# Two-layer trunk with spatial gating, latent attention and squared-ReLU feed-forward blocks

A Trainium2 kernel in Tile, and a series of changes to it. Each change is traced through the code, then its result is given.

The kernel transposes the input into feature-major blocks and multiplies in float32r, with the operands of most products split into a high and a low part and three passes taken. Large products follow a seven-product two-by-two block scheme: `resident` builds seven operand sets `X`, and `pair_block` and `down` combine weight pieces into PSUM banks that hold running sums. TensorE multiplies and transposes, VectorE and ScalarE split, scale and evacuate, GpSimd combines weight blocks, and DRAM scratch such as `g_d`, `y_d` and `o_d` carries results between stages. Most SBUF tiles come from rings whose tiles share a tag (`act`, `wp`, `wrp`, `stp`, `t2p`), and a slot returns once the last accessor of its tile is done. The scheduler derives all semaphores from the accesses to tiles, so data dependences and slot releases order the work.

## The inputs

The reference program's inputs, by name, type and shape:

~~~text
x: float32 [1, 1024, 1024]
positions: int32 [1, 1024]
norm_mix_g: float32 [2, 1024]
norm_mlp_g: float32 [2, 1024]
a_w_in: float32 [1, 1024, 4096]
a_ln_v_g: float32 [1, 2048]
a_ln_v_b: float32 [1, 2048]
a_w_s: float32 [1, 8, 128, 128]
a_b_s: float32 [1, 8, 128]
a_w_out: float32 [1, 2048, 1024]
b_w_q_a: float32 [1, 1024, 384]
b_q_norm_g: float32 [1, 384]
b_w_q_b: float32 [1, 384, 1536]
b_w_o: float32 [1, 1024, 1024]
kv_src_norm_g: float32 [1024]
kv_w_a: float32 [1024, 320]
kv_a_norm_g: float32 [256]
kv_w_b: float32 [256, 2048]
mlp_w1: float32 [2, 1024, 4096]
mlp_w2: float32 [2, 4096, 1024]
final_norm_g: float32 [1024]
~~~

## The kernel

This version passes the check below.

~~~python
import math
from contextlib import ExitStack
import concourse.bass as bass
import concourse.tile as tile
from concourse import mybir
from concourse.masks import make_identity
from concourse._compat import with_exitstack
F32 = mybir.dt.float32
F32R = mybir.dt.float32r
I32 = mybir.dt.int32
BF16 = mybir.dt.bfloat16
AF = mybir.ActivationFunctionType
ALU = mybir.AluOpType
AX = mybir.AxisListType
PSUM = bass.MemoryType.PSUM
DRAM = bass.MemoryType.DRAM
P = 128
S = 1024
D = 1024
NT = S // P
NK = D // P
GATE = 2 * D
GROUPS = 8
BLK = 128
H = 8
DN = 128
DR = 64
DV = 128
QL = 384
KVL = 256
DFF = 4 * D
EPS = 1e-6
THETA = 10000.0
CHUNK = 64
NEG = -3.0e38
N_SLOT = 31
N_W = 6
N_WR = 4
N_ST = 4
N_T2 = 7
def _inv_2pi_pieces(n):
    import numpy as np
    from fractions import Fraction
    pi = Fraction(314159265358979323846264338327950288419716939937510, 10 ** 50)
    rest = 1 / (2 * pi)
    out = []
    for _ in range(n):
        e = math.floor(math.log2(abs(float(rest))))
        q = Fraction(2) ** (e - 11)
        v = round(rest / q) * q
        out.append(float(v))
        rest -= v
    return out
@with_exitstack
def trunk_kernel(ctx: ExitStack, tc: tile.TileContext, ins, out):
    nc = tc.nc
    cpool = ctx.enter_context(tc.tile_pool(name="cpool", bufs=1))
    act = ctx.enter_context(tc.tile_pool(name="act", bufs=N_SLOT))
    wp = ctx.enter_context(tc.tile_pool(name="wp", bufs=N_W))
    wrp = ctx.enter_context(tc.tile_pool(name="wrp", bufs=N_WR))
    stp = ctx.enter_context(tc.tile_pool(name="stp", bufs=N_ST))
    t2p = ctx.enter_context(tc.tile_pool(name="t2p", bufs=N_T2))
    dpool = ctx.enter_context(tc.tile_pool(name="dpool", bufs=1, space=DRAM))
    pup = ctx.enter_context(tc.tile_pool(name="pup", bufs=2, space=PSUM))
    psp = ctx.enter_context(tc.tile_pool(name="psp", bufs=4, space=PSUM))
    uid = [0]
    def nm(s):
        uid[0] += 1
        return f"{s}{uid[0]}"
    def slot(shape, dt, name):
        return act.tile(shape, dt, tag="s", name=nm(name))
    def wslot(shape, dt, name):
        return wp.tile(shape, dt, tag="w", name=nm(name))
    def t2(shape, name, dt=F32):
        return t2p.tile(shape, dt, tag="t2", name=nm(name))
    def pu(name):
        return pup.tile([P, 2, 512], F32, tag="pu", name=nm(name))
    def ps(name):
        return psp.tile([P, 512], F32, tag="ps", name=nm(name))
    def flat(ap):
        return ap.rearrange("p a b -> p (a b)")
    tmp = t2([P, 2, P], "tmp0")
    make_identity(nc, tmp[:, 0])
    identr = cpool.tile([P, P], F32R, name="identr")
    nc.vector.tensor_copy(identr, tmp[:, 0])
    nc.vector.memset(tmp[:, 1], 1.0)
    onesr = cpool.tile([P, P], F32R, name="onesr")
    nc.vector.tensor_copy(onesr, tmp[:, 1])
    ident = identr.bitcast(F32)
    ones = onesr.bitcast(F32)
    xin = ins["x"].rearrange("o (t p) d -> (o t) p d", p=P)
    xt = []
    for t in range(4):
        xx = slot([P, D], F32, "x")
        nc.sync.dma_start(xx, xin[t])
        xt.append(xx)
    rows = [
        ("mix0", ins["norm_mix_g"][0], 8), ("mix1", ins["norm_mix_g"][1], 8),
        ("mlp0", ins["norm_mlp_g"][0], 8), ("mlp1", ins["norm_mlp_g"][1], 8),
        ("lng", ins["a_ln_v_g"][0], 16), ("lnb", ins["a_ln_v_b"][0], 16),
        ("final", ins["final_norm_g"], 8), ("src", ins["kv_src_norm_g"], 8),
        ("qn", ins["b_q_norm_g"][0], 3), ("kvn", ins["kv_a_norm_g"], 2),
    ]
    nrow = sum(n for _, _, n in rows)
    grow = t2([nrow, P], "grow")
    gcol = {}
    r0 = 0
    for name, ap, n in rows:
        nc.scalar.dma_start(grow[r0:r0 + n, :], ap.rearrange("(r p) -> r p", p=P))
        gcol[name] = r0
        r0 += n
    gT = cpool.tile([P, nrow], F32, name="gT")
    gps = ps("gps")
    nc.tensor.transpose(gps[:, :nrow], grow, ident[:nrow, :nrow])
    nc.vector.tensor_copy(gT, gps[:, :nrow])
    def gain(name, k):
        c = gcol[name] + k
        return gT[:, c:c + 1]
    def rsqrt(dst, src, mult, n):
        xx = cpool.tile([P, 8], F32, tag="rs_x", bufs=2, name=nm("rsx"))[:, :n]
        ii = cpool.tile([P, 8], I32, tag="rs_i", bufs=2, name=nm("rsi"))[:, :n]
        aa = cpool.tile([P, 8], F32, tag="rs_a", bufs=2, name=nm("rsa"))[:, :n]
        yy = cpool.tile([P, 8], F32, tag="rs_y", bufs=2, name=nm("rsy"))[:, :n]
        nc.vector.tensor_scalar(xx, src, mult, EPS, op0=ALU.mult, op1=ALU.add)
        nc.vector.tensor_scalar(ii, xx.bitcast(I32), 1, None, op0=ALU.logical_shift_right)
        nc.vector.tensor_scalar(yy.bitcast(I32), ii, -1.0, float(0x5F3759DF), op0=ALU.mult, op1=ALU.add)
        for it in range(4):
            nc.vector.scalar_tensor_tensor(aa, yy, -0.5, xx, op0=ALU.mult, op1=ALU.mult)
            nc.vector.tensor_tensor(aa, aa, yy, op=ALU.mult)
            nc.vector.scalar_tensor_tensor(dst if it == 3 else yy, aa, 1.5, yy, op0=ALU.add, op1=ALU.mult)
    def tok_sums(ssq, j, name):
        p = ps(name)
        for t in range(4):
            nc.tensor.matmul(p[:, t:t + 1], lhsT=ssq[:, (4 * j + t) * P:(4 * j + t + 1) * P], rhs=ones[:, 0:1],
                             start=True, stop=True)
        return p[:, 0:4]
    def bcast_rows(dst, col, j):
        pp = ps("bcp")
        for t in range(4):
            dg = cpool.tile([P, P], F32, tag="dg", bufs=2, name=nm("dg"))
            nc.vector.tensor_scalar(dg, ident, col[:, 4 * j + t:4 * j + t + 1], None, op0=ALU.mult)
            nc.tensor.matmul(pp[:, t * P:(t + 1) * P], lhsT=ones, rhs=dg, start=True, stop=True)
        nc.vector.tensor_copy(dst[:, j * 512:(j + 1) * 512], pp)
    def split(hi, lo, src):
        nc.scalar.copy(hi, src)
        nc.vector.tensor_tensor(lo, src, hi.bitcast(F32), op=ALU.subtract)
    def split_gain(hi, lo, src, g):
        nc.scalar.mul(hi, src, g)
        nc.vector.scalar_tensor_tensor(lo, src, g, hi.bitcast(F32), op0=ALU.mult, op1=ALU.subtract)
    PASSES = ((0, 0), (0, 1), (1, 0))
    def quarter(raw):
        q = []
        for p in range(4):
            x = slot([P, 2, 512], F32R, "xq")
            split(x[:, 0], x[:, 1], raw[p // 2][:, p % 2])
            q.append(x)
        return q
    def tsum(dst, a, b, op):
        for x, y, z in zip(dst, a, b):
            nc.vector.tensor_tensor(flat(x), flat(y), flat(z), op=op)
    def w_piece(src):
        w = wslot([P, 2, 4, P], F32R, "w")
        split(w[:, 0], w[:, 1], src)
        return w
    def prod(o, w, xq, first):
        for p in range(4):
            for ip, (wi, xi) in enumerate(PASSES):
                nc.tensor.matmul(o, lhsT=w[:, wi, p, :], rhs=xq[p][:, xi, :],
                                 start=first and p == 0 and ip == 0, stop=p == 3 and ip == 2,
                                 skip_group_check=True)
    def load_rows(src, k_par, csl, pool=None):
        shape = [P, 4, csl.stop - csl.start]
        r = slot(shape, F32, "wr") if pool == "s" else wrp.tile(shape, F32, tag="wr", name=nm("wr"))
        nc.sync.dma_start(r, src[k_par][:, :, csl])
        return r
    def by_parity(w):
        return w.rearrange("(p i q) c -> i q p c", i=2, q=P)
    def resident(raw, flip):
        B = {(a, b): raw[(a ^ flip, b ^ flip)] for a in range(2) for b in range(2)}
        X = {1: quarter(B[0, 0])}
        tsum(B[0, 0], B[0, 1], B[0, 0], ALU.subtract)
        X[5] = quarter(B[0, 0])
        tsum(B[0, 0], B[1, 1], B[0, 0], ALU.subtract)
        X[6] = quarter(B[0, 0])
        X[3] = quarter(B[1, 1])
        tsum(B[0, 1], B[1, 1], B[0, 1], ALU.subtract)
        X[7] = quarter(B[0, 1])
        X[2] = quarter(B[1, 0])
        tsum(B[0, 0], B[1, 0], B[0, 0], ALU.subtract)
        X[4] = quarter(B[0, 0])
        return X
    def pair_block(X, R, finish):
        lo, hi = slice(0, P), slice(P, 2 * P)
        ac = pu("ac")
        a, c = ac[:, 0], ac[:, 1]
        A11, A21, A12, A22 = R[0][:, :, lo], R[0][:, :, hi], R[1][:, :, lo], R[1][:, :, hi]
        w1 = w_piece(A11)
        S1 = stp.tile([P, 4, P], F32, tag="st", name=nm("S1"))
        nc.gpsimd.tensor_tensor(S1, A21, A22, op=ALU.add)
        S2 = stp.tile([P, 4, P], F32, tag="st", name=nm("S2"))
        nc.gpsimd.tensor_tensor(S2, S1, A11, op=ALU.subtract)
        nc.gpsimd.tensor_tensor(A21, A11, A21, op=ALU.subtract)
        prod(a, w1, X[1], True)
        o11 = t2([P, 512], "o11")
        nc.scalar.copy(o11, a)
        prod(c, w_piece(S1), X[5], True)
        o22 = t2([P, 512], "o22")
        nc.scalar.copy(o22, c)
        w6 = w_piece(S2)
        nc.gpsimd.tensor_tensor(S2, A12, S2, op=ALU.subtract)
        prod(a, w6, X[6], False)
        o12 = t2([P, 512], "o12")
        nc.scalar.copy(o12, a)
        prod(c, w_piece(S2), X[3], False)
        nc.vector.tensor_tensor(o12, c, o12, op=ALU.add)
        finish(0, 1, o12, False)
        prod(a, w_piece(A21), X[7], False)
        nc.vector.tensor_tensor(o22, a, o22, op=ALU.add)
        finish(1, 1, o22, False)
        b = ps("b")
        prod(b, w_piece(A12), X[2], True)
        nc.vector.tensor_tensor(o11, b, o11, op=ALU.add)
        finish(0, 0, o11, False)
        prod(a, w_piece(A22), X[4], False)
        finish(1, 0, a, True)
    def scratch(n, name):
        return dpool.tile([n, 2, 2, 2, P, 2, 512], F32, name=name)
    h_d = [scratch(1, f"h_d{i}")[0] for i in range(4)]
    y_d = [scratch(4, f"y_d{i}") for i in range(2)]
    g_d = scratch(2, "g_d")
    o_d = scratch(1, "o_d")
    NF = DR // 2
    cosT = cpool.tile([P, NT, NF], F32, name="cosT")
    sinT = cpool.tile([P, NT, NF], F32, name="sinT")
    def rope_tables():
        import numpy as np
        pos = t2([NT, 2, P], "pos")
        pos_i = pos[:, 0].bitcast(I32)
        nc.sync.dma_start(pos_i, ins["positions"].rearrange("o (t p) -> (o t) p", p=P))
        nc.vector.tensor_copy(pos[:, 1], pos_i)
        pps = ps("pps")
        nc.tensor.transpose(pps[:, :NT], pos[:, 1], ident[:NT, :NT])
        posT = cpool.tile([P, NT], F32, name="posT")
        nc.vector.tensor_copy(posT, pps[:, :NT])
        invf = (THETA ** (-np.arange(0, DR, 2) / float(DR))).astype(np.float32)
        fr = slot([P, 4, NT * NF], F32, "rope_f")
        it = t2([P, 2, NT * NF], "rope_i", I32)
        rr = t2([P, NT * NF], "rope_r", F32R)
        ang, lo, acc, f = (fr[:, i] for i in range(4))
        invt = cpool.tile([P, NF], F32, name="invt")
        for j in range(NF):
            nc.gpsimd.memset(invt[:, j:j + 1], float(invf[j]))
        for t in range(NT):
            nc.vector.tensor_scalar(ang[:, t * NF:(t + 1) * NF], invt, posT[:, t:t + 1], None, op0=ALU.mult)
        nc.vector.tensor_copy(rr, ang)
        hi = rr.bitcast(F32)
        nc.vector.tensor_tensor(lo, ang, hi, op=ALU.subtract)
        pieces = _inv_2pi_pieces(5)
        first = True
        for a, ps_ in ((hi, pieces[:5]), (lo, pieces[:4])):
            for c in ps_:
                nc.vector.tensor_scalar(it[:, 0], a, c, None, op0=ALU.mult)
                nc.vector.scalar_tensor_tensor(acc if first else f, a, c, it[:, 0], op0=ALU.mult, op1=ALU.subtract)
                if not first:
                    nc.vector.tensor_tensor(acc, acc, f, op=ALU.add)
                first = False
        nc.vector.tensor_copy(it[:, 0], acc)
        nc.vector.tensor_tensor(acc, acc, it[:, 0], op=ALU.subtract)
        def wrap(u):
            nc.vector.scalar_tensor_tensor(u, u, 0.5, u, op0=ALU.is_gt, op1=ALU.subtract)
            nc.vector.scalar_tensor_tensor(u, u, 0.5, u, op0=ALU.is_gt, op1=ALU.subtract)
        wrap(acc)
        nc.vector.tensor_scalar(f, acc, 0.25, None, op0=ALU.add)
        wrap(f)
        nc.scalar.activation(flat(sinT), acc, AF.Sin, scale=2.0 * math.pi)
        nc.scalar.activation(flat(cosT), f, AF.Sin, scale=2.0 * math.pi)
    def rope(dst, src, t0, nt, nh):
        c = cosT[:, t0:t0 + nt, :].unsqueeze(2).broadcast_to([P, nt, nh, NF])
        s = sinT[:, t0:t0 + nt, :].unsqueeze(2).broadcast_to([P, nt, nh, NF])
        x1, x2 = src[:, :, :, 0:NF], src[:, :, :, NF:DR]
        for (p1, p2, op, d) in ((x1, x2, ALU.subtract, dst[:, :, :, 0:NF]), (x2, x1, ALU.add, dst[:, :, :, NF:DR])):
            tt = t2([P, 2, nt, nh, NF], "rt")
            nc.vector.tensor_tensor(tt[:, 0], p1, c, op=ALU.mult)
            nc.vector.tensor_tensor(tt[:, 1], p2, s, op=ALU.mult)
            nc.vector.tensor_tensor(d, tt[:, 0], tt[:, 1], op=op)
    ssx = cpool.tile([P, NT], F32, name="ssx")
    rx = cpool.tile([P, NT], F32, name="rx")
    rbc = cpool.tile([P, S], F32, tag="rbc", name="rbc_u")
    raw0 = {}
    for j in range(2):
        if j == 1:
            xt = []
            for t in range(4, NT):
                xx = slot([P, D], F32, "x")
                nc.sync.dma_start(xx, xin[t])
                xt.append(xx)
        for i in range(2):
            raw0[i, j] = [slot([P, 2, 512], F32, "xr") for _ in range(2)]
            for pp in range(2):
                hr = slot([P, 2, 512], F32, "hr")
                for p2 in range(2):
                    k = 2 * (2 * pp + p2) + i
                    pt = ps("xtp")
                    for t in range(4):
                        nc.tensor.transpose(pt[:, t * P:(t + 1) * P], xt[t][:, k * P:(k + 1) * P], ident)
                    nc.scalar.mul(raw0[i, j][pp][:, p2], pt, gain("mix0", k))
                    nc.vector.tensor_copy(hr[:, p2], pt)
                nc.scalar.dma_start(h_d[0][i, j, pp], hr)
        for t in range(4):
            junk = t2([P, D], "junk", BF16)
            nc.scalar.activation(junk, xt[t], AF.Square, accum_out=ssx[:, 4 * j + t:4 * j + t + 1])
        rsqrt(rx[:, 4 * j:4 * j + 4], ssx[:, 4 * j:4 * j + 4], 1.0 / D, 4)
        bcast_rows(rbc, rx, j)
    X0 = resident(raw0, 0)
    w_in = by_parity(ins["a_w_in"][0])
    v_d = dpool.tile([GROUPS, 2, P, 4, 256], F32, name="v_d")
    stats = cpool.tile([P, NT, GROUPS, 6], F32, name="stats")
    for g2 in range(GROUPS // 2):
        c0 = GATE + g2 * 512
        R = {(m, a): load_rows(w_in, a, slice(c0 + m * 256, c0 + (m + 1) * 256))
             for a, m in ((0, 0), (1, 0), (0, 1), (1, 1))}
        def tok_prod(o, src, xq, first):
            w = [wslot([P, 4, 256], F32R, "wv") for _ in range(2)]
            split(w[0], w[1], src)
            for t in range(4):
                oo = o[t // 2][:, (t % 2) * 256:(t % 2 + 1) * 256]
                for p in range(4):
                    for ip, (wi, xi) in enumerate(((0, 0), (1, 0), (0, 1))):
                        nc.tensor.matmul(oo, lhsT=xq[p][:, xi, t * P:(t + 1) * P], rhs=w[wi][:, p, :],
                                         start=first and t % 2 == 0 and p == 0 and ip == 0,
                                         stop=p == 3 and ip == 2, skip_group_check=True)
        def bank(ap):
            return ap.rearrange("p (a b) -> p a b", b=256)
        def v_out(V, m, j, psum=None):
            for t in range(4):
                src = V[:, t, :] if psum is None else psum[t // 2][:, (t % 2) * 256:(t % 2 + 1) * 256]
                nc.scalar.activation(V[:, t, :], src, AF.Gelu, scale=rx[:, 4 * j + t:4 * j + t + 1])
                nc.vector.bn_stats(stats[:, 4 * j + t, 2 * g2 + m, :], V[:, t, :])
            nc.scalar.dma_start(v_d[2 * g2 + m, j], V)
        at = pu("va")
        a = [at[:, 0], at[:, 1]]
        tok_prod(a, R[0, 0], X0[1], True)
        V11 = slot([P, 4, 256], F32, "V")
        for q in range(2):
            nc.scalar.copy(V11[:, 2 * q:2 * q + 2], bank(a[q]))
        b = [ps("vb") for _ in range(2)]
        tok_prod(b, R[0, 1], X0[2], True)
        for q in range(2):
            nc.vector.tensor_tensor(V11[:, 2 * q:2 * q + 2], bank(b[q]), V11[:, 2 * q:2 * q + 2], op=ALU.add)
        v_out(V11, 0, 0)
        S1 = wslot([P, 4, 256], F32, "vS1")
        nc.gpsimd.tensor_tensor(S1, R[1, 0], R[1, 1], op=ALU.add)
        c = [ps("vc") for _ in range(2)]
        tok_prod(c, S1, X0[5], True)
        V22 = slot([P, 4, 256], F32, "V")
        for q in range(2):
            nc.scalar.copy(V22[:, 2 * q:2 * q + 2], bank(c[q]))
        nc.gpsimd.tensor_tensor(S1, S1, R[0, 0], op=ALU.subtract)
        tok_prod(a, S1, X0[6], False)
        V12 = slot([P, 4, 256], F32, "V")
        for q in range(2):
            nc.scalar.copy(V12[:, 2 * q:2 * q + 2], bank(a[q]))
        nc.gpsimd.tensor_tensor(R[0, 0], R[0, 0], R[1, 0], op=ALU.subtract)
        tok_prod(a, R[0, 0], X0[7], False)
        for q in range(2):
            nc.vector.tensor_tensor(V22[:, 2 * q:2 * q + 2], bank(a[q]), V22[:, 2 * q:2 * q + 2], op=ALU.add)
        v_out(V22, 1, 1)
        tok_prod(a, R[1, 1], X0[4], False)
        v_out(slot([P, 4, 256], F32, "V"), 1, 0, a)
        nc.gpsimd.tensor_tensor(S1, R[0, 1], S1, op=ALU.subtract)
        tok_prod(c, S1, X0[3], False)
        for q in range(2):
            nc.vector.tensor_tensor(V12[:, 2 * q:2 * q + 2], bank(c[q]), V12[:, 2 * q:2 * q + 2], op=ALU.add)
        v_out(V12, 0, 1)
    mv = cpool.tile([P, NT, 2], F32, name="mv")
    for t in range(NT):
        nc.vector.bn_aggr(mv[:, t, :], stats[:, t].rearrange("p g s -> p (g s)"))
    rstd = cpool.tile([P, NT], F32, name="rstd")
    rsqrt(rstd, mv[:, :, 1], 1.0, NT)
    def spatial(g):
        wsb = cpool.tile([P, 2, P], F32, tag="wsb", bufs=2, name=nm("wsb"))
        nc.sync.dma_start(wsb[:, 0], ins["a_w_s"][0, g])
        nc.sync.dma_start(wsb[:, 1], ins["a_b_s"][0, g:g + 1].broadcast_to([P, BLK]))
        nc.vector.memset(wsb[0:CHUNK, 0, CHUNK:BLK], 0.0)
        wps = ps("wsp")
        nc.tensor.transpose(wps[:, 0:P], wsb[:, 0], ident)
        wsT = cpool.tile([P, 2, P], F32R, tag="wsT", bufs=2, name=nm("wsT"))
        split(wsT[:, 0], wsT[:, 1], wps[:, 0:P])
        for part in range(2):
            nc.tensor.matmul(wps[:, P:2 * P], lhsT=onesr, rhs=wsT[:, part], start=part == 0, stop=part == 1)
        B2 = cpool.tile([P, 2, P], F32, tag="B2", bufs=2, name=nm("B2"))
        for m in range(2):
            nc.vector.scalar_tensor_tensor(B2[:, m, :], wps[:, P:2 * P], gain("lnb", 2 * g + m), wsb[:, 1],
                                           op0=ALU.mult, op1=ALU.add)
        return wsT, B2
    spat = [spatial(0)]
    for g in range(GROUPS):
        R = [load_rows(w_in, a, slice(g * 256, (g + 1) * 256)) for a in range(2)]
        wsT, B2 = spat.pop(0)
        if g + 1 < GROUPS:
            spat.append(spatial(g + 1))
        V = []
        for j in range(2):
            v = slot([P, 4, 256], F32, "V")
            nc.sync.dma_start(v, v_d[g, j])
            for t in range(4):
                nc.vector.tensor_scalar(v[:, t, :], v[:, t, :], mv[:, 4 * j + t, 0:1], rstd[:, 4 * j + t:4 * j + t + 1],
                                        op0=ALU.subtract, op1=ALU.mult)
            V.append(v)
        def gate(m, j, u, in_psum):
            sl = slice(j * 512, (j + 1) * 512)
            if in_psum:
                src, u = u, t2([P, 512], "u")
                nc.vector.tensor_tensor(u, src, rbc[:, sl], op=ALU.mult)
            else:
                nc.vector.tensor_tensor(u, u, rbc[:, sl], op=ALU.mult)
            nc.scalar.activation(u, u, AF.Gelu)
            vh = wslot([P, 2, 4, P], F32R, "vh")
            split(vh[:, 0], vh[:, 1], V[j][:, :, m * P:(m + 1) * P])
            pv = ps("svp")
            for t in range(4):
                for ip, (vi, wi) in enumerate(PASSES):
                    nc.tensor.matmul(pv[:, t * P:(t + 1) * P], lhsT=vh[:, vi, t, :], rhs=wsT[:, wi, :],
                                     start=ip == 0, stop=ip == 2)
            sv = t2([P, 4, P], "sv")
            nc.vector.scalar_tensor_tensor(
                sv, pv.rearrange("p (a b) -> p a b", b=P), gain("lng", 2 * g + m),
                B2[:, m, :].unsqueeze(1).broadcast_to([P, 4, P]), op0=ALU.mult, op1=ALU.add)
            nc.gpsimd.tensor_tensor(u, u, flat(sv), op=ALU.mult)
            nc.scalar.dma_start(g_d[g // 4, m, j, g % 4 // 2][:, g % 2], u)
        pair_block(X0, R, gate)
    def down(y, nch, wsrc, hprev, hnext, scale_bc, after):
        acc = {(i, j): [slot([P, 2, 512], F32, "acc") for _ in range(2)] for i in range(2) for j in range(2)}
        def fin(i, j, p):
            x = acc[i, j][p // 2][:, p % 2]
            if scale_bc is not None:
                nc.vector.tensor_tensor(x, x, scale_bc[:, j * 512:(j + 1) * 512], op=ALU.mult)
            hn = t2([P, 512], "hn")
            nc.sync.dma_start(hn, hprev[i, j, p // 2][:, p % 2])
            nc.vector.tensor_tensor(hn, hn, x, op=ALU.add)
            if hnext is not None:
                nc.scalar.dma_start(hnext[i, j, p // 2][:, p % 2], hn)
            after(i, j, p, hn, x)
        for ch in range(nch):
            wk = by_parity(wsrc[ch * 1024:(ch + 1) * 1024])
            B, R = {}, []
            def loadB(i, j):
                B[i, j] = []
                for pp in range(2):
                    r = slot([P, 2, 512], F32, "yr")
                    nc.sync.dma_start(r, y[ch, i, j, pp])
                    B[i, j].append(r)
            loadB(0, 0)
            R.append([load_rows(wk, a, slice(0, 256)) for a in range(2)])
            loadB(1, 0)
            for m in range(1, 4):
                R.append([load_rows(wk, a, slice(m * 256, (m + 1) * 256), "s" if m >= 2 else None) for a in range(2)])
            loadB(0, 1)
            loadB(1, 1)
            lo, hi = slice(0, P), slice(P, 2 * P)
            at = [pu("da") for _ in range(2)]
            a = [at[m // 2][:, m % 2] for m in range(4)]
            def put(i, j, m, src, last):
                x = acc[i, j][m // 2][:, m % 2]
                if ch == 0 and (i, j, m) not in seen:
                    nc.scalar.copy(x, src)
                    seen.add((i, j, m))
                else:
                    nc.vector.tensor_tensor(x, src, x, op=ALU.add)
                if last and ch == nch - 1:
                    fin(i, j, m)
            if ch == 0:
                seen = set()
            xq = quarter(B[0, 0])
            for m in range(4):
                prod(a[m], w_piece(R[m][0][:, :, lo]), xq, True)
                put(0, 0, m, a[m], False)
            xq = quarter(B[1, 0])
            for m in range(4):
                b = ps("db")
                prod(b, w_piece(R[m][1][:, :, lo]), xq, True)
                put(0, 0, m, b, True)
            tsum(B[0, 0], B[0, 1], B[0, 0], ALU.subtract)
            xq = quarter(B[0, 0])
            for m in range(4):
                A11, A21, A12, A22 = R[m][0][:, :, lo], R[m][0][:, :, hi], R[m][1][:, :, lo], R[m][1][:, :, hi]
                S1 = stp.tile([P, 4, P], F32, tag="st", name=nm("S1"))
                nc.gpsimd.tensor_tensor(S1, A21, A22, op=ALU.add)
                nc.gpsimd.tensor_tensor(A21, A11, A21, op=ALU.subtract)
                nc.gpsimd.tensor_tensor(A11, S1, A11, op=ALU.subtract)
                nc.gpsimd.tensor_tensor(A12, A12, A11, op=ALU.subtract)
                c = ps("dc")
                prod(c, w_piece(S1), xq, True)
                put(1, 1, m, c, False)
                put(0, 1, m, c, False)
            tsum(B[0, 0], B[1, 1], B[0, 0], ALU.subtract)
            xq = quarter(B[0, 0])
            for m in range(4):
                prod(a[m], w_piece(R[m][0][:, :, lo]), xq, False)
                put(0, 1, m, a[m], False)
            tsum(B[0, 1], B[1, 1], B[0, 1], ALU.subtract)
            xq = quarter(B[0, 1])
            for m in range(4):
                prod(a[m], w_piece(R[m][0][:, :, hi]), xq, False)
                put(1, 1, m, a[m], True)
            tsum(B[1, 0], B[1, 0], B[0, 0], ALU.subtract)
            xq = quarter(B[1, 0])
            for m in range(4):
                prod(a[m], w_piece(R[m][1][:, :, hi]), xq, False)
                put(1, 0, m, a[m], True)
            xq = quarter(B[1, 1])
            for m in range(4):
                c = ps("dc")
                prod(c, w_piece(R[m][1][:, :, lo]), xq, True)
                put(0, 1, m, c, True)
        return acc
    def squares(ssq, i, j, p, hn):
        sl = slice(j * 512, (j + 1) * 512)
        if (i, p) == (0, 0):
            nc.scalar.activation(ssq[:, sl], hn, AF.Square)
        else:
            sq = t2([P, 512], "sq")
            nc.scalar.activation(sq, hn, AF.Square)
            nc.gpsimd.tensor_tensor(ssq[:, sl], ssq[:, sl], sq, op=ALU.add)
    def collector(gname):
        ssq = cpool.tile([P, S], F32, tag="ssq", name=nm("ssq"))
        order = {}
        def after(i, j, p, hn, x):
            if gname is None:
                nc.scalar.copy(x, hn)
            else:
                nc.scalar.mul(x, hn, gain(gname, 2 * p + i))
            first = order.setdefault(j, (i, p))
            squares(ssq, *((0, j, 0) if first == (i, p) else (1, j, 1)), hn)
        return ssq, after
    ssq1, after1 = collector("mlp0")
    raw1 = down(g_d, 2, ins["a_w_out"][0], h_d[0], h_d[1], None, after1)
    def mlp(l, raw, ssq, hprev, hnext, after):
        w1 = by_parity(ins["mlp_w1"][l])
        X = resident(raw, 1)
        rb = None
        for f in range(DFF // 256):
            R = [load_rows(w1, a ^ 1, slice(f * 256, (f + 1) * 256)) for a in range(2)]
            def relu2(m, b, z, in_psum):
                j = b ^ 1
                if in_psum:
                    src, z = z, t2([P, 512], "y")
                    nc.scalar.activation(z, src, AF.Relu)
                    nc.scalar.activation(z, z, AF.Square)
                else:
                    nc.vector.scalar_tensor_tensor(z, z, 0.0, z, op0=ALU.max, op1=ALU.mult)
                nc.scalar.dma_start(y_d[l][f // 4, m, j, f % 4 // 2][:, f % 2], z)
            pair_block(X, R, relu2)
            if f == 0:
                r2 = cpool.tile([P, NT], F32, tag="r2", bufs=1, name=nm("r2"))
                rb = cpool.tile([P, S], F32, tag="rbc", name=nm("rbc"))
                for j in range(2):
                    rj = r2[:, 4 * j:4 * j + 4]
                    nc.vector.tensor_scalar(rj, tok_sums(ssq, j, "tsum"), 1.0 / D, EPS, op0=ALU.mult, op1=ALU.add)
                    nc.vector.reciprocal(rj, rj)
                    bcast_rows(rb, r2, j)
        return down(y_d[l], 4, ins["mlp_w2"][l], hprev, hnext, rb, after)
    ssq2, after2 = collector(None)
    raw2 = mlp(0, raw1, ssq1, h_d[1], h_d[2], after2)
    rope_tables()
    rh = cpool.tile([P, NT], F32, name="rh")
    X2 = {}
    for j in range(2):
        rsqrt(rh[:, 4 * j:4 * j + 4], tok_sums(ssq2, j, "sums2"), 1.0 / D, 4)
        for i in range(2):
            X2[i, j] = quarter(raw2[i, j])
    def latent(wsrc, gname, cols, nlat, tag):
        wt = []
        for k in range(NK):
            r = t2([P, cols], tag + "wr")
            nc.sync.dma_start(r, wsrc[k * P:(k + 1) * P, :])
            w = slot([P, 2, cols], F32R, tag + "w")
            split_gain(w[:, 0], w[:, 1], r, gain(gname, k))
            wt.append(w)
        raw = [slot([P, 2, cols], F32, tag + "raw") for _ in range(NT // 2)]
        ss = cpool.tile([P, NT], F32, name=tag + "ss")
        rl = cpool.tile([P, NT], F32, name=tag + "rl")
        for t in range(NT):
            j, tt = t // 4, t % 4
            o = ps("lps")[:, :cols]
            for k in range(NK):
                for ip, (wi, xi) in enumerate(((0, 0), (1, 0), (0, 1))):
                    nc.tensor.matmul(o, lhsT=X2[k % 2, j][k // 2][:, xi, tt * P:(tt + 1) * P], rhs=wt[k][:, wi, :],
                                     start=k == 0 and ip == 0, stop=k == NK - 1 and ip == 2)
            rr = raw[t // 2][:, t % 2, :]
            nc.scalar.mul(rr, o, rh[:, t:t + 1])
            junk = t2([P, QL], "junk")
            nc.scalar.activation(junk[:, :nlat], rr[:, :nlat], AF.Square, accum_out=ss[:, t:t + 1])
            if tt == 3:
                rsqrt(rl[:, 4 * j:4 * j + 4], ss[:, 4 * j:4 * j + 4], 1.0 / nlat, 4)
        return raw, rl
    def latent_T(raw, rl, nlat, gn, tag):
        T = [[None, None] for _ in range(nlat // P)]
        for j in range(2):
            for t in range(4 * j, 4 * j + 4):
                rr = raw[t // 2][:, t % 2, :nlat]
                nc.vector.tensor_scalar(rr, rr, rl[:, t:t + 1], None, op0=ALU.mult)
            for k in range(nlat // P):
                pt = ps("ltp")
                for t in range(4):
                    tb = 4 * j + t
                    nc.tensor.transpose(pt[:, t * P:(t + 1) * P], raw[tb // 2][:, tb % 2, k * P:(k + 1) * P], ident)
                T[k][j] = slot([P, 2, 512], F32R, tag + "T")
                split_gain(T[k][j][:, 0], T[k][j][:, 1], pt, gain(gn, k))
        return T
    kvraw, kvrl = latent(ins["kv_w_a"], "src", KVL + DR, KVL, "kv")
    qraw, qrl = latent(ins["b_w_q_a"][0], "mix1", QL, QL, "q")
    ckvT = latent_T(kvraw, kvrl, KVL, "kvn", "kv")
    kpe = []
    for j in range(2):
        kr = t2([P, 4, 1, DR], "kr")
        for q in range(2):
            rope(kr[:, 2 * q:2 * q + 2], kvraw[2 * j + q][:, :, KVL:KVL + DR].unsqueeze(2), 4 * j + 2 * q, 2, 1)
        kh = t2([P, 4, 2, DR], "kh", F32R)
        kl = t2([P, 4, 2, DR], "kl", F32R)
        for d in range(2):
            nc.vector.tensor_copy(kh[:, :, d, :], kr[:, :, 0, :])
            nc.vector.tensor_tensor(kl[:, :, d, :], kr[:, :, 0, :], kh[:, :, d, :].bitcast(F32), op=ALU.subtract)
        kp = slot([P, 2, 512], F32R, "kpe")
        for part, kx in ((0, kh), (1, kl)):
            pt = ps("kpt")
            for i in range(4):
                nc.tensor.transpose(pt[:, i * P:(i + 1) * P].bitcast(F32R), flat(kx[:, i]), identr)
            nc.vector.tensor_copy(kp[:, part], pt)
        kpe.append(kp)
    cqT = latent_T(qraw, qrl, QL, "qn", "q")
    wqb = ins["b_w_q_b"][0].rearrange("(k p) (h c) -> p k h c", p=P, c=DN + DR)
    wkvb = ins["kv_w_b"].rearrange("(k p) (h c) -> p k h c", p=P, c=DN + DV)
    def rope_queries(hh):
        w = []
        for k in range(3):
            r = t2([P, 4, DR], "wqr")
            nc.sync.dma_start(r, wqb[:, k, 4 * hh:4 * hh + 4, DN:DN + DR])
            ww = t2([P, 2, 4 * DR], "wqp", F32R)
            split(ww[:, 0], ww[:, 1], flat(r))
            w.append(ww)
        qpe = [slot([P, S], F32R, "qpe") for _ in range(4)]
        for j in range(2):
            qq = []
            for q in range(2):
                o = ps("qpps")
                for t2_ in range(2):
                    t = 2 * q + t2_
                    for k in range(3):
                        for ip, (wi, xi) in enumerate(((0, 0), (1, 0), (0, 1))):
                            nc.tensor.matmul(o[:, t2_ * 256:(t2_ + 1) * 256], lhsT=cqT[k][j][:, xi, t * P:(t + 1) * P],
                                             rhs=w[k][:, wi, :], start=k == 0 and ip == 0, stop=k == 2 and ip == 2)
                rot = t2([P, 2, 4, DR], "rot")
                rope(rot, o.rearrange("p (a b c) -> p a b c", a=2, b=4), 4 * j + 2 * q, 2, 4)
                qx = slot([P, 2, 4, 2, DR], F32R, "qx")
                for t2_ in range(2):
                    split(qx[:, t2_, :, 0, :], qx[:, t2_, :, 1, :], rot[:, t2_])
                qq.append(qx)
            for h in range(4):
                pt = ps("qpt")
                for t in range(4):
                    nc.tensor.transpose(pt[:, t * P:(t + 1) * P].bitcast(F32R), flat(qq[t // 2][:, t % 2, h]), identr)
                nc.vector.tensor_copy(qpe[h][:, j * 512:(j + 1) * 512], pt)
        return qpe
    def small_w(src, nk, cols, name):
        r = t2([P, nk, cols], name + "r")
        nc.sync.dma_start(r, src)
        w = slot([P, 2, nk, cols], F32R, name)
        split(w[:, 0], w[:, 1], r)
        return w
    def project(w, T, name):
        res = []
        for j in range(2):
            o = ps(name + "p")
            for k in range(len(T)):
                for ip, (wi, xi) in enumerate(PASSES):
                    nc.tensor.matmul(o, lhsT=w[:, wi, k, :], rhs=T[k][j][:, xi, :],
                                     start=k == 0 and ip == 0, stop=k == len(T) - 1 and ip == 2)
            x = slot([P, 2, 512], F32R, name)
            split(x[:, 0], x[:, 1], o)
            res.append(x)
        return res
    def values(hp):
        wv = slot([P, 2, 2, 2 * DV], F32R, "wv")
        for k in range(2):
            r = t2([P, 2, DV], "wvr")
            nc.sync.dma_start(r, wkvb[:, k, 2 * hp:2 * hp + 2, DN:DN + DV])
            split(wv[:, 0, k], wv[:, 1, k], flat(r))
        vt = []
        for tp in range(NT // 2):
            o = ps("vvps")
            for i in range(2):
                t = 2 * tp + i
                for k in range(2):
                    for ip, (wi, xi) in enumerate(((0, 0), (1, 0), (0, 1))):
                        nc.tensor.matmul(o[:, i * 256:(i + 1) * 256],
                                         lhsT=ckvT[k][t // 4][:, xi, (t % 4) * P:(t % 4 + 1) * P], rhs=wv[:, wi, k, :],
                                         start=k == 0 and ip == 0, stop=k == 1 and ip == 2)
            v = slot([P, 2, 2, 2 * DV], F32R, "vt")
            split(v[:, 0], v[:, 1], o.rearrange("p (a b) -> p a b", b=256))
            vt.append(v)
        return vt
    def keys(h):
        return project(small_w(wkvb[:, :, h, 0:DN], 2, DN, "wk"), ckvT, "kt")
    def queries(h):
        return project(small_w(wqb[:, :, h, 0:DN], 3, DN, "wq"), cqT, "qt")
    scale = float(DN + DR) ** -0.5
    def attend(h, qt, kt, qpe, vt):
        vsl = slice((h % 2) * DV, (h % 2 + 1) * DV)
        of = None
        for jp in range(NT // 2):
            nkb = 2 * jp + 2
            if jp % 2 == 0:
                of = t2([P, 512], "of")
            prob = []
            for i in (2 * jp, 2 * jp + 1):
                nk = (i + 1) * P
                scf = flat(pu("sc"))
                ti = slice((i % 4) * P, (i % 4 + 1) * P)
                qp = qpe[:, i * P:(i + 1) * P]
                ql = qt[i // 4]
                ops = [(ql[:, 0, ti], kt, 0), (ql[:, 0, ti], kt, 1), (ql[:, 1, ti], kt, 0), (qp, kpe, 0), (qp, kpe, 1)]
                for io, (lh, kk, part) in enumerate(ops):
                    for c in range((nk + 511) // 512):
                        n = min(512, nk - c * 512)
                        nc.tensor.matmul(scf[:, c * 512:c * 512 + n], lhsT=lh, rhs=kk[c][:, part, 0:n],
                                         start=io == 0, stop=io == len(ops) - 1)
                nc.vector.memset(scf[0:CHUNK, nk - CHUNK:nk], NEG)
                mx = cpool.tile([P, 4], F32, tag="mx", bufs=4, name=nm("mx"))
                nc.vector.tensor_reduce(mx[:, 0:1], scf[:, :nk], axis=AX.X, op=ALU.max)
                nc.vector.tensor_scalar(mx[:, 1:2], mx[:, 0:1], -scale, None, op0=ALU.mult)
                pr = slot([P, S], F32, "prob")
                nc.scalar.activation(pr[:, :nk], scf[:, :nk], AF.Exp, bias=mx[:, 1:2], scale=scale, accum_out=mx[:, 2:3])
                nc.vector.reciprocal(mx[:, 3:4], mx[:, 2:3])
                nc.vector.tensor_scalar(pr[:, :nk], pr[:, :nk], mx[:, 3:4], None, op0=ALU.mult)
                prob.append(pr)
            PT = []
            for g in range(jp + 1):
                pt = ps("ptp")
                blocks = [(0, 0), (0, 1), (1, 0), (1, 1)] if g < jp else [(0, 0), (0, 1), (1, 1)]
                for n, (b, ii) in enumerate(blocks):
                    kb = 2 * g + b
                    nc.tensor.transpose(pt[:, n * P:(n + 1) * P], prob[ii][:, kb * P:(kb + 1) * P], ident)
                n = len(blocks) * P
                x = slot([P, 2, 512], F32R, "PT")
                split(x[:, 0, :n], x[:, 1, :n], pt[:, :n])
                PT.append(x)
            po = ps("po")
            for kb in range(nkb):
                q0 = P if kb == nkb - 1 else 0
                r0_ = 256 * (kb % 2)
                for ip, (vi, pi) in enumerate(PASSES):
                    nc.tensor.matmul(po[:, q0:256], lhsT=vt[kb // 2][:, vi, kb % 2, vsl],
                                     rhs=PT[kb // 2][:, pi, r0_:r0_ + 256 - q0],
                                     start=(kb == 0 and ip == 0), stop=(kb == nkb - 1 and ip == 2))
            nc.scalar.copy(of[:, (jp % 2) * 256:(jp % 2 + 1) * 256], po[:, :256])
            if jp % 2 == 1:
                nc.scalar.dma_start(o_d[0, h % 2, jp // 2, h // 4][:, h // 2 % 2], of)
    vt, qpe = None, []
    for h in range(H):
        if h % 2 == 0:
            vt = values(h // 2)
        kt = keys(h)
        if h % 4 == 0:
            qpe = rope_queries(h // 4)
        qt = queries(h)
        attend(h, qt, kt, qpe[h % 4], vt)
    ssq3, after3 = collector("mlp1")
    raw3 = down(o_d, 1, ins["b_w_o"][0], h_d[2], h_d[3], None, after3)
    ot = {}
    ssq4 = cpool.tile([P, S], F32, tag="ssq", name="ssq4")
    rf4 = cpool.tile([P, NT], F32, name="rf4")
    count = [0, 0]
    def after4(i, j, p, hn, x):
        nc.scalar.mul(x, hn, gain("final", 2 * p + i))
        pt = ps("fin")
        for t in range(4):
            nc.tensor.transpose(pt[:, t * P:(t + 1) * P], x[:, t * P:(t + 1) * P], ident)
        if (p, j) not in ot:
            ot[p, j] = slot([P, 4, 256], F32, "ot")
        nc.vector.tensor_copy(ot[p, j][:, :, i * P:(i + 1) * P], pt.rearrange("p (a b) -> p a b", b=P))
        squares(ssq4, *((0, j, 0) if count[j] == 0 else (1, j, 1)), hn)
        count[j] += 1
        if count[j] == NK:
            rj = rf4[:, 4 * j:4 * j + 4]
            rsqrt(rj, tok_sums(ssq4, j, "sums4"), 1.0 / D, 4)
            od = out[0].rearrange("(j t q) d -> j q t d", j=2, q=P)
            for p_ in range(4):
                for t in range(4):
                    o = ot[p_, j][:, t, :]
                    if t % 2 == 0:
                        nc.vector.tensor_scalar(o, o, rj[:, t:t + 1], None, op0=ALU.mult)
                    else:
                        nc.scalar.mul(o, o, rj[:, t:t + 1])
                nc.sync.dma_start(od[j][:, :, p_ * 256:(p_ + 1) * 256], ot[p_, j])
    mlp(1, raw3, ssq3, h_d[3], None, after4)
_INS = ["x", "positions", "norm_mix_g", "norm_mlp_g", "a_w_in", "a_ln_v_g", "a_ln_v_b", "a_w_s",
        "a_b_s", "a_w_out", "b_w_q_a", "b_q_norm_g", "b_w_q_b", "b_w_o", "kv_src_norm_g", "kv_w_a",
        "kv_a_norm_g", "kv_w_b", "mlp_w1", "mlp_w2", "final_norm_g"]
def kernel(**inputs):
    import numpy as np
    import concourse.bacc as bacc
    from concourse.bass_utils import run_bass_kernel_spmd
    nc = bacc.Bacc("TRN2", target_bir_lowering=False, num_devices=1)
    arrays, aps = {}, {}
    for name in _INS:
        a = np.ascontiguousarray(inputs[name])
        arrays[f"in_{name}_dram"] = a
        aps[name] = nc.dram_tensor(f"in_{name}_dram", a.shape, mybir.dt.from_np(a.dtype), kind="ExternalInput").ap()
    out = nc.dram_tensor("out_0_dram", (1, S, D), F32, kind="ExternalOutput").ap()
    with tile.TileContext(nc) as tc:
        trunk_kernel(tc, aps, out)
    r = run_bass_kernel_spmd(nc, [arrays], core_ids=[0])
    return r.results[0]["out_0_dram"]
~~~

## The check

Each version is built for the chip and then run in the instruction-level simulator with its race detector on. The run must end, and the outputs must be finite and agree with the reference within bounds. A version can fail by a data race (a PSUM bank conflict among them), a semaphore race, a deadlock, NaN or inf, wrong values, a read of memory that it has not written, or a refusal by the build. The simulator fills memory that was never written with NaN and refuses most reads of bytes that still belong to an earlier tile. Tile gives a tile its slot at its first write; tiles of one tag take their slots in the order in which the code first writes them, while other ready work may be reordered; a deadlock over slots is found when the kernel is built.

## Change 1, to the kernel above

~~~diff
--- before.py
+++ after.py
@@ -34,10 +34,10 @@
 CHUNK = 64
 NEG = -3.0e38
 N_SLOT = 31
-N_W = 6
+N_W = 7
 N_WR = 4
 N_ST = 4
-N_T2 = 7
+N_T2 = 6
 def _inv_2pi_pieces(n):
     import numpy as np
     from fractions import Fraction
@@ -377,8 +377,9 @@
         nc.vector.bn_aggr(mv[:, t, :], stats[:, t].rearrange("p g s -> p (g s)"))
     rstd = cpool.tile([P, NT], F32, name="rstd")
     rsqrt(rstd, mv[:, :, 1], 1.0, NT)
-    def spatial(g):
-        wsb = cpool.tile([P, 2, P], F32, tag="wsb", bufs=2, name=nm("wsb"))
+    for g in range(GROUPS):
+        R = [load_rows(w_in, a, slice(g * 256, (g + 1) * 256)) for a in range(2)]
+        wsb = t2([P, 2, P], "wsb")
         nc.sync.dma_start(wsb[:, 0], ins["a_w_s"][0, g])
         nc.sync.dma_start(wsb[:, 1], ins["a_b_s"][0, g:g + 1].broadcast_to([P, BLK]))
         nc.vector.memset(wsb[0:CHUNK, 0, CHUNK:BLK], 0.0)
@@ -392,13 +393,6 @@
         for m in range(2):
             nc.vector.scalar_tensor_tensor(B2[:, m, :], wps[:, P:2 * P], gain("lnb", 2 * g + m), wsb[:, 1],
                                            op0=ALU.mult, op1=ALU.add)
-        return wsT, B2
-    spat = [spatial(0)]
-    for g in range(GROUPS):
-        R = [load_rows(w_in, a, slice(g * 256, (g + 1) * 256)) for a in range(2)]
-        wsT, B2 = spat.pop(0)
-        if g + 1 < GROUPS:
-            spat.append(spatial(g + 1))
         V = []
         for j in range(2):
             v = slot([P, 4, 256], F32, "V")
~~~

The change moves the body of `spatial` into the group loop, takes `wsb` from the `t2` ring instead of `cpool`, and sets `N_W` to 7 and `N_T2` to 6. Two things are to be checked: whether six `t2` slots can serve `wsb` beside `o11`, `o22`, `o12`, `u` and `sv` without a circular wait, and whether all SBUF pools together fit in a partition.

Per group the `t2` ring is first written as `wsb`, `o11`, `o22`, `o12`, three `sv`, `u` and a last `sv`. `wsb` is last read by the `nc.vector.scalar_tensor_tensor(B2[:, m, :], ...)` lines, which need no further `t2` tile. At the first `sv`, `o11`, `o22` and `o12` must all stay, so with `wsb` and `sv` itself five slots are taken. From there each `gate` call needs only tiles already written plus its own `u` and `sv`, so older ones drain and six slots close no circle. Outside the loop, `rope_queries` keeps three `wqp` tiles beside one `rt` and `rot`, five again.

In KiB per partition, `act` takes 31 x 4 = 124, `wp` 7 x 4 = 28, `wrp` 16, `stp` 8 and `t2p` 6 x 2 = 12, together 188. In `cpool`, `rbc` and `ssq` take 8, the pairs of `wsT` and `B2` 4, `cosT`, `sinT` and the `dg` pair 3, `stats` 1.5, `identr` and `onesr` 1, and the small tiles under 1.3. The total stays under 206.8, and the Trainium skill (SBUF — State Buffer) leaves about 208 usable.

Verdict: it passes the check.

Result: the version passed the check.

## Change 2, to the kernel above

~~~diff
--- before.py
+++ after.py
@@ -34,10 +34,10 @@
 CHUNK = 64
 NEG = -3.0e38
 N_SLOT = 31
-N_W = 6
+N_W = 7
 N_WR = 4
 N_ST = 4
-N_T2 = 7
+N_T2 = 6
 def _inv_2pi_pieces(n):
     import numpy as np
     from fractions import Fraction
~~~

The change raises `N_W` from 6 to 7 and lowers `N_T2` from 7 to 6, leaving everything else as it was. Two things are to be checked: whether `t2p` with six slots can serve every set of `t2` tiles live at once, and whether the pools, with `wsb` still double-buffered in `cpool`, together fit in the SBUF bytes of a partition.

In a group, `t2p` is first written as `o11`, `o22`, `o12`, three `sv`, `u` and a last `sv`. At the first `sv` four tiles must be live, and each `gate` call then needs only its own `u` and `sv`. `rope_queries` keeps three `wqp` tiles beside one `rt` and `rot`, which makes five, and `fin` uses `hn` and `sq`. Six slots serve each of these sets.

The bytes are counted in KiB per partition. `act` takes 31 x 4 = 124, `wp` 7 x 4 = 28, `wrp` 4 x 4 = 16 and `stp` 4 x 2 = 8, together 176. In `cpool`, `rbc` and `ssq` take 8, the pairs of `wsb`, `wsT` and `B2` 6, `cosT`, `sinT` and the `dg` pair 3, `stats` 1.5, `identr` and `onesr` 1, and `gT` with the small statistics 1.25, which is over 20.6.

The Trainium skill (SBUF — State Buffer) gives 224 - 16 = 208 usable. 208 - 176 - 20.6 leaves under 11.4, while `t2p`, the last SBUF pool opened, asks for 6 x 2 = 12. The build cannot place it.

Verdict: the build refuses it.

Result: the version was refused by the build.

~~~text
ValueError: Not enough space for pool "t2p" with 12 kb per partition, max_allocated=0 in MemoryType.SB. There was 11.09375 kb per partition left
  Pool allocated at kernel.py:62
  line 812, in kernel: trunk_kernel(tc, aps, out)
~~~

## Change 3, to the kernel above

~~~diff
--- before.py
+++ after.py
@@ -320,7 +320,7 @@
         R = {(m, a): load_rows(w_in, a, slice(c0 + m * 256, c0 + (m + 1) * 256))
              for a, m in ((0, 0), (1, 0), (0, 1), (1, 1))}
         def tok_prod(o, src, xq, first):
-            w = [wslot([P, 4, 256], F32R, "wv") for _ in range(2)]
+            w = [slot([P, 4, 256], F32R, "wv") for _ in range(2)]
             split(w[0], w[1], src)
             for t in range(4):
                 oo = o[t // 2][:, (t % 2) * 256:(t % 2 + 1) * 256]
~~~

The change takes the two `wv` tiles of `tok_prod` from the `act` pool through `slot` instead of from `wp` through `wslot`. Two things are to be checked: whether each `wv` tile stays intact until the last matmul of its `tok_prod` has read it, and whether the 31 slots of `act` can hold `X0`, the live `V` tiles and a `wv` pair at every call.

`split(w[0], w[1], src)` writes both tiles, and the matmuls of the same call read `w[wi]`. A slot returns only after the last accessor of its tile, so each `wv` tile that gets a slot stays intact for its readers.

`X0` comes from seven calls of `quarter`, 7 x 4 = 28 tiles, which leaves three of the 31 slots. At `g2` = 0, `V11` leaves after its DMA to `v_d`, and the earlier `wv` pairs leave after their matmuls. `V22` is then written by the copy from `c`, and `V12` by the copy from `a`, so 30 slots are held. Next comes `tok_prod(a, R[0, 0], X0[7], False)`: its `w[0]` takes slot 31, and its `w[1]` finds none.

`w[0]` leaves after matmuls of a call that also needs `w[1]`. `V22` leaves after it adds this very product. `V12` leaves after the `X0[3]` product, whose `wv` pair comes behind `w[1]` in the tag. The `X0` tiles are read again in the next trip, whose pairs come behind it too. All 31 holders wait for `w[1]`, and `w[1]` waits for one of them: a deadlock.

Verdict: it deadlocks.

Result: the version deadlocked.

~~~text
DeadlockException: Deadlock detected!
Tile wsb255_2471 (needed by I-2472, InstDMACopy from kernel.py::382) is waiting for a slot of tag 'wsb' of pool 'cpool' (bufs=2); all of that tag's slots are held by wsb214_2212, wsb220_2230.
Tile wr128_885 (needed by I-886, InstDMACopy from kernel.py::174) is waiting for a slot of tag 'wr' of pool 'wrp' (bufs=4); all of that tag's slots are held by wr101_453, wr126_881, wr127_883, wr98_447.
[cut]
~~~

## Change 4, on top of change 1

~~~diff
--- before.py
+++ after.py
@@ -33,11 +33,8 @@
 THETA = 10000.0
 CHUNK = 64
 NEG = -3.0e38
-N_SLOT = 31
-N_W = 7
-N_WR = 4
-N_ST = 4
-N_T2 = 6
+N_SLOT = 41
+N_T2 = 10
 def _inv_2pi_pieces(n):
     import numpy as np
     from fractions import Fraction
@@ -56,9 +53,6 @@
     nc = tc.nc
     cpool = ctx.enter_context(tc.tile_pool(name="cpool", bufs=1))
     act = ctx.enter_context(tc.tile_pool(name="act", bufs=N_SLOT))
-    wp = ctx.enter_context(tc.tile_pool(name="wp", bufs=N_W))
-    wrp = ctx.enter_context(tc.tile_pool(name="wrp", bufs=N_WR))
-    stp = ctx.enter_context(tc.tile_pool(name="stp", bufs=N_ST))
     t2p = ctx.enter_context(tc.tile_pool(name="t2p", bufs=N_T2))
     dpool = ctx.enter_context(tc.tile_pool(name="dpool", bufs=1, space=DRAM))
     pup = ctx.enter_context(tc.tile_pool(name="pup", bufs=2, space=PSUM))
@@ -69,8 +63,6 @@
         return f"{s}{uid[0]}"
     def slot(shape, dt, name):
         return act.tile(shape, dt, tag="s", name=nm(name))
-    def wslot(shape, dt, name):
-        return wp.tile(shape, dt, tag="w", name=nm(name))
     def t2(shape, name, dt=F32):
         return t2p.tile(shape, dt, tag="t2", name=nm(name))
     def pu(name):
@@ -159,7 +151,7 @@
         for x, y, z in zip(dst, a, b):
             nc.vector.tensor_tensor(flat(x), flat(y), flat(z), op=op)
     def w_piece(src):
-        w = wslot([P, 2, 4, P], F32R, "w")
+        w = slot([P, 2, 4, P], F32R, "w")
         split(w[:, 0], w[:, 1], src)
         return w
     def prod(o, w, xq, first):
@@ -168,9 +160,8 @@
                 nc.tensor.matmul(o, lhsT=w[:, wi, p, :], rhs=xq[p][:, xi, :],
                                  start=first and p == 0 and ip == 0, stop=p == 3 and ip == 2,
                                  skip_group_check=True)
-    def load_rows(src, k_par, csl, pool=None):
-        shape = [P, 4, csl.stop - csl.start]
-        r = slot(shape, F32, "wr") if pool == "s" else wrp.tile(shape, F32, tag="wr", name=nm("wr"))
+    def load_rows(src, k_par, csl):
+        r = slot([P, 4, csl.stop - csl.start], F32, "wr")
         nc.sync.dma_start(r, src[k_par][:, :, csl])
         return r
     def by_parity(w):
@@ -195,9 +186,9 @@
         a, c = ac[:, 0], ac[:, 1]
         A11, A21, A12, A22 = R[0][:, :, lo], R[0][:, :, hi], R[1][:, :, lo], R[1][:, :, hi]
         w1 = w_piece(A11)
-        S1 = stp.tile([P, 4, P], F32, tag="st", name=nm("S1"))
+        S1 = t2([P, 4, P], "S1")
         nc.gpsimd.tensor_tensor(S1, A21, A22, op=ALU.add)
-        S2 = stp.tile([P, 4, P], F32, tag="st", name=nm("S2"))
+        S2 = t2([P, 4, P], "S2")
         nc.gpsimd.tensor_tensor(S2, S1, A11, op=ALU.subtract)
         nc.gpsimd.tensor_tensor(A21, A11, A21, op=ALU.subtract)
         prod(a, w1, X[1], True)
@@ -320,7 +311,7 @@
         R = {(m, a): load_rows(w_in, a, slice(c0 + m * 256, c0 + (m + 1) * 256))
              for a, m in ((0, 0), (1, 0), (0, 1), (1, 1))}
         def tok_prod(o, src, xq, first):
-            w = [wslot([P, 4, 256], F32R, "wv") for _ in range(2)]
+            w = [slot([P, 4, 256], F32R, "wv") for _ in range(2)]
             split(w[0], w[1], src)
             for t in range(4):
                 oo = o[t // 2][:, (t % 2) * 256:(t % 2 + 1) * 256]
@@ -348,7 +339,7 @@
         for q in range(2):
             nc.vector.tensor_tensor(V11[:, 2 * q:2 * q + 2], bank(b[q]), V11[:, 2 * q:2 * q + 2], op=ALU.add)
         v_out(V11, 0, 0)
-        S1 = wslot([P, 4, 256], F32, "vS1")
+        S1 = slot([P, 4, 256], F32, "vS1")
         nc.gpsimd.tensor_tensor(S1, R[1, 0], R[1, 1], op=ALU.add)
         c = [ps("vc") for _ in range(2)]
         tok_prod(c, S1, X0[5], True)
@@ -383,15 +374,15 @@
         nc.sync.dma_start(wsb[:, 0], ins["a_w_s"][0, g])
         nc.sync.dma_start(wsb[:, 1], ins["a_b_s"][0, g:g + 1].broadcast_to([P, BLK]))
         nc.vector.memset(wsb[0:CHUNK, 0, CHUNK:BLK], 0.0)
-        wps = ps("wsp")
-        nc.tensor.transpose(wps[:, 0:P], wsb[:, 0], ident)
+        wp = ps("wsp")
+        nc.tensor.transpose(wp[:, 0:P], wsb[:, 0], ident)
         wsT = cpool.tile([P, 2, P], F32R, tag="wsT", bufs=2, name=nm("wsT"))
-        split(wsT[:, 0], wsT[:, 1], wps[:, 0:P])
+        split(wsT[:, 0], wsT[:, 1], wp[:, 0:P])
         for part in range(2):
-            nc.tensor.matmul(wps[:, P:2 * P], lhsT=onesr, rhs=wsT[:, part], start=part == 0, stop=part == 1)
+            nc.tensor.matmul(wp[:, P:2 * P], lhsT=onesr, rhs=wsT[:, part], start=part == 0, stop=part == 1)
         B2 = cpool.tile([P, 2, P], F32, tag="B2", bufs=2, name=nm("B2"))
         for m in range(2):
-            nc.vector.scalar_tensor_tensor(B2[:, m, :], wps[:, P:2 * P], gain("lnb", 2 * g + m), wsb[:, 1],
+            nc.vector.scalar_tensor_tensor(B2[:, m, :], wp[:, P:2 * P], gain("lnb", 2 * g + m), wsb[:, 1],
                                            op0=ALU.mult, op1=ALU.add)
         V = []
         for j in range(2):
@@ -409,7 +400,7 @@
             else:
                 nc.vector.tensor_tensor(u, u, rbc[:, sl], op=ALU.mult)
             nc.scalar.activation(u, u, AF.Gelu)
-            vh = wslot([P, 2, 4, P], F32R, "vh")
+            vh = slot([P, 2, 4, P], F32R, "vh")
             split(vh[:, 0], vh[:, 1], V[j][:, :, m * P:(m + 1) * P])
             pv = ps("svp")
             for t in range(4):
@@ -436,7 +427,7 @@
                 nc.scalar.dma_start(hnext[i, j, p // 2][:, p % 2], hn)
             after(i, j, p, hn, x)
         for ch in range(nch):
-            wk = by_parity(wsrc[ch * 1024:(ch + 1) * 1024])
+            wp = by_parity(wsrc[ch * 1024:(ch + 1) * 1024])
             B, R = {}, []
             def loadB(i, j):
                 B[i, j] = []
@@ -445,10 +436,10 @@
                     nc.sync.dma_start(r, y[ch, i, j, pp])
                     B[i, j].append(r)
             loadB(0, 0)
-            R.append([load_rows(wk, a, slice(0, 256)) for a in range(2)])
+            R.append([load_rows(wp, a, slice(0, 256)) for a in range(2)])
             loadB(1, 0)
             for m in range(1, 4):
-                R.append([load_rows(wk, a, slice(m * 256, (m + 1) * 256), "s" if m >= 2 else None) for a in range(2)])
+                R.append([load_rows(wp, a, slice(m * 256, (m + 1) * 256)) for a in range(2)])
             loadB(0, 1)
             loadB(1, 1)
             lo, hi = slice(0, P), slice(P, 2 * P)
@@ -478,7 +469,7 @@
             xq = quarter(B[0, 0])
             for m in range(4):
                 A11, A21, A12, A22 = R[m][0][:, :, lo], R[m][0][:, :, hi], R[m][1][:, :, lo], R[m][1][:, :, hi]
-                S1 = stp.tile([P, 4, P], F32, tag="st", name=nm("S1"))
+                S1 = t2([P, 4, P], "S1")
                 nc.gpsimd.tensor_tensor(S1, A21, A22, op=ALU.add)
                 nc.gpsimd.tensor_tensor(A21, A11, A21, op=ALU.subtract)
                 nc.gpsimd.tensor_tensor(A11, S1, A11, op=ALU.subtract)
~~~

The change removes the pools `wp`, `wrp` and `stp`, serves their tiles from `act` with 41 slots and `t2p` with 10, and renames two locals to `wp`. Two things are to be checked: whether `act` can serve `X0`, `R`, `V`, `vS1` and the weight pieces without a circular wait, and whether `t2p` can hold `S1` and `S2` beside `o11`, `o22`, `o12` and the `finish` tiles.

In a `g2` trip `act` holds 28 tiles of `X0`, four of `R`, `vS1`, and a `wv` pair per `tok_prod`. `V11` leaves after its DMA. At the `X0[3]` call, `V22`, `V12` and the unnamed fourth `V` bring the count to 28 + 4 + 1 + 3 + 2 = 38 of 41, even if none left early. In the group loop it is 28 + 2 `R` + 2 `V` + one piece + `vh` = 34. In `down`, `acc`, `B` and `R` take 8 each, `xq` 4, a piece 1 and `ot` 8, together 37. Each count takes in every tile that must be live together, so a tile behind it waits only for tiles whose readers have all they need, and the ring drains.

`t2p` is first written as `wsb`, `S1`, `S2`, `o11`, `o22`, `o12`, `sv`: seven of ten. `S1` leaves after `w_piece(S1)` and `S2` after `w_piece(S2)`, both before `finish(0, 1, o12, False)`; later `gate` tiles wait only for finished ones.

The two pools take 164 + 20 = 184 KiB and `cpool` under 19, inside the 208 usable. The two `wp` locals are a PSUM tile and a DRAM view, each used in its own scope.

Verdict: it passes the check.

Result: the version passed the check.

## Change 5, to the kernel above

~~~diff
--- before.py
+++ after.py
@@ -337,8 +337,7 @@
                 nc.scalar.activation(V[:, t, :], src, AF.Gelu, scale=rx[:, 4 * j + t:4 * j + t + 1])
                 nc.vector.bn_stats(stats[:, 4 * j + t, 2 * g2 + m, :], V[:, t, :])
             nc.scalar.dma_start(v_d[2 * g2 + m, j], V)
-        at = pu("va")
-        a = [at[:, 0], at[:, 1]]
+        a = [ps("va") for _ in range(2)]
         tok_prod(a, R[0, 0], X0[1], True)
         V11 = slot([P, 4, 256], F32, "V")
         for q in range(2):
~~~

The change allocates the two `va` accumulators as separate `ps` tiles instead of the two halves of one `pu` tile. Two things are to be checked: whether the four buffers of `psp` can serve `va`, `vb` and `vc` in their order of first write without a circular wait, and whether each `a` bank keeps its running sum from `X0[1]` through `X0[6]`, `X0[7]` and `X0[4]`.

`psp` has four buffers, and a `g2` trip first writes `va`, `va`, `vb`, `vb`, `vc`, `vc`. The `vb` tiles are last read by the VectorE adds into `V11`, which need only their own product and the copies from `a`; their two buffers then serve `vc`. The `va` tiles stay until the last `v_out` with `a`, and the `vc` tiles until the add into `V12`. None of these readers needs a further `ps` tile, so the peak is four and the next trip finds its buffers.

Each `va` tile is [P, 512] F32, 2 KiB, one bank. With `first` True, `start` is set once per bank, at `t % 2 == 0`, `p == 0`, `ip == 0`. The Trainium skill (PSUM — Partial Sum Buffer) states that such a matmul clears the written bits of the whole bank, and that one without the flag adds where the bit is set and overwrites where it is clear. The odd `t` half therefore starts by overwriting. The calls for `X0[6]`, `X0[7]` and `X0[4]` pass False and add. The evacuations between them only read, and each bank belongs to its tile until `v_out`.

Verdict: it passes the check.

Result: the version passed the check.

## Change 6, on top of change 4

~~~diff
--- before.py
+++ after.py
@@ -33,8 +33,11 @@
 THETA = 10000.0
 CHUNK = 64
 NEG = -3.0e38
-N_SLOT = 41
-N_T2 = 10
+N_SLOT = 31
+N_W = 6
+N_WR = 4
+N_ST = 4
+N_T2 = 7
 def _inv_2pi_pieces(n):
     import numpy as np
     from fractions import Fraction
~~~

The change sets `N_SLOT` to 31 and `N_T2` to 7 and defines `N_W`, `N_WR` and `N_ST` again, with the pools otherwise as they stand. Two things are to be checked: whether `t2p` can hold `S1`, `S2`, `o11`, `o22`, `o12` and the `gate` tiles, and whether `act` can hold `X0` together with the `R`, `V`, `vS1` and `wv` tiles live beside it.

`t2p` is first written per group as `wsb`, `S1`, `S2`, `o11`, `o22`, `o12`, `sv`, which is seven tiles for seven slots. `wsb` leaves after `B2`, `S1` after `w_piece(S1)` and `S2` after `w_piece(S2)`, none of which needs a further `t2` tile. Later `gate` tiles wait only for tiles that drain, so this ring holds.

In `act`, `X0` is seven calls of `quarter`, 7 x 4 = 28 tiles, and 31 - 28 leaves three slots. `load_rows` now draws from the same tag, and the trip `g2` = 0 begins with four loads. The first three fill slots 29, 30 and 31. The fourth, `R[1, 1]`, needs a 32nd.

The three loaded `R` tiles leave only after readers such as `split(w[0], w[1], src)` and the GpSimd add into `S1`, whose `wv` and `vS1` tiles belong to the same tag and come after `R[1, 1]` in first-write order. The 28 tiles of `X0` leave only after matmuls that read those `wv` tiles. `R[1, 1]` waits for a holder and every holder waits behind `R[1, 1]`: a deadlock. The constants `N_W`, `N_WR` and `N_ST` size no pool here.

Verdict: it deadlocks.

Result: the version deadlocked.

~~~text
DeadlockException: Deadlock detected!
Tile wr101_444 (needed by I-445, InstDMACopy from kernel.py::168) is waiting for a slot of tag 's' of pool 'act' (bufs=31); all of that tag's slots are held by wr100_442, wr98_438, wr99_440, xq70_344, xq71_347, xq72_350, xq73_353, xq74_358, xq75_361, xq76_364, xq77_367, xq78_372, xq79_375, xq80_378, xq81_381, xq82_384, xq83_387, xq84_390, xq85_393, xq86_398, xq87_401, xq88_404, xq89_407, xq90_410, xq91_413, xq92_416, xq93_419, xq94_424, xq95_427, xq96_430, xq97_433.
If the tiles on a line above must be live at the same time, raise bufs= for their tag or give some of them another tag.
  line 799, in kernel: with tile.TileContext(nc) as tc:
~~~
